# A change to a kernel

A Trainium2 kernel in raw Bass. Each change is traced through the code before it is run; then its result is given, and at the end why.

## The inputs

From the reference program:

~~~python
D_MODEL = 1024
BATCH = 1
SEQ = 256
DEPTH = 2
GRID_W = 64
CTX_LEN = 256
N_MIXERS = 4
N_MOD = 9
BLOCK_Q = 128
ROPE_BASE = 10000.0
EPS = 1e-6
NEG_INF = -1e30
D_FF = 2816
GQA_HEADS = 16
GQA_KV_HEADS = 4
GQA_HEAD_DIM = 64
GQA_WINDOW = 128
DIFF_HEADS = 8
DIFF_HEAD_DIM = 64
HGRN_HEADS = 8
HGRN_KEY_DIM = 128
HGRN_VAL_DIM = D_MODEL // HGRN_HEADS
HGRN_CHUNK = 64
MLA_HEADS = 16
MLA_Q_LORA = 256
MLA_KV_LORA = 256
MLA_NOPE = 64
MLA_ROPE = 32
MLA_V_DIM = 64
RET_HEADS = 4
RET_DK = 128
RET_DV = 128
RET_CHUNK = 128
RET_THETA = 10000.0
DIL_HEADS = 8
DIL_DH = 64
DIL_PATTERNS = ((128, 1), (512, 4), (2048, 16))
DIL_BLOCK = 128
ROPE_THETA = 500000.0
ROT_DIM = DIL_DH // 4
GLA_HEADS = 4
GLA_DK = (D_MODEL // 2) // GLA_HEADS
GLA_DV = D_MODEL // GLA_HEADS
GLA_LOWRANK = 16
GLA_TAU = 16.0
GLA_CHUNK = 64
FFN_HIDDEN = 2816
EVEN_IN = sum(EVEN_SIZES)
EVEN_MIX = RET_HEADS * RET_DV + DIL_HEADS * DIL_DH
GLA_IN = sum(GLA_SIZES)
GLA_MIX = GLA_HEADS * GLA_DV
def setup_inputs(seed=0):
    out = dict(first_inputs(seed))
    for name, value in second_inputs(seed + 1).items():
        if name != "x":
            out[name + "_2"] = value
    return out
def setup_inputs(seed=0):
    import zlib
    import numpy as np
    out = dict(_drawn_inputs(seed))
    spreads = {}
    factors = {'gqa_sinks': 8.0, 'diff_subln_w': 2.794, 'gla_b_a_2': 2.782}
    for name, (base, spread) in spreads.items():
        noise = np.random.default_rng([zlib.crc32(name.encode()), seed]).standard_normal(out[name].shape)
        drawn = base * np.exp(spread * noise) if base else spread * noise
        out[name] = jnp.asarray(drawn.astype(out[name].dtype))
    for name, factor in factors.items():
        out[name] = (out[name] * factor).astype(out[name].dtype)
    return out
~~~

## The kernel

This version passes the check below. Parts that the changes do not touch are left out, as marked.

~~~python
import math
from contextlib import ExitStack
import numpy as np
import concourse.bass as bass
from concourse import mybir
F32 = mybir.dt.float32
F32R = mybir.dt.float32r
U32 = mybir.dt.uint32
ACTF = mybir.ActivationFunctionType
ALU = mybir.AluOpType
AX = mybir.AxisListType
P = 128
S = 256
D = 1024
DT = D // P
# ... lines 16 to 21 left out
H_GQA, KV_GQA, HD = 16, 4, 64
# ... lines 23 to 25 left out
H_GLA, GLA_DV, GLA_C, GLA_R = 4, 256, 64, 16
# ... lines 27 to 37 left out
def rope_angles(kind):
    pos = np.arange(S, dtype=np.float32)
    if kind == "axial":
# ... lines 41 to 43 left out
        return np.tile(ang, (1, 2)).T
# ... lines 45 to 50 left out
    one = np.concatenate([ang, ang, np.zeros((S, 48), np.float32)], -1)
    return np.tile(one, (1, 2)).T
def constants():
    c = {}
    i, j = np.arange(S)[:, None], np.arange(S)[None, :]
    for kind in ("axial", "ret", "dil"):
        ang = rope_angles(kind).astype(np.float32)
        c[f"{kind}_cos"], c[f"{kind}_sin"] = np.cos(ang), np.sin(ang)
    c["axial_rot"] = rope_rotation(64, 16, 64)
    c["ret_rot"] = rope_rotation(128, 64, 128)
    c["dil_rot"] = rope_rotation(16, 8, 64)
    swap = np.zeros((P, P), np.float32)
    swap[np.arange(P), (np.arange(P) + 64) % P] = 1.0
# ... lines 64 to 71 stand in the diff
        count += (dist >= 0) & (dist <= window) & (dist % dil == 0)
    c["dil_mask"] = np.where(count > 0, np.log(np.maximum(count, 1)) * 8.0, NEG).reshape(2, P, S).transpose(1, 0, 2)
    decay = np.zeros((P, H_RET, 384))
    for h in range(H_RET):
        log_g = np.log(1.0 - 2.0 ** (-5.0 - h))
        m = np.where(dist >= 0, np.exp(log_g * np.maximum(dist, 0)), 0.0).T * 128 ** -0.5
# ... lines 78 to 80 left out
    a, b = np.arange(P)[:, None], np.arange(P)[None, :]
    inside = (a // GLA_C == b // GLA_C) & (a <= b)
    c["gla_sum"] = inside / 16.0
    c["gla_mask"] = np.tile(inside, (1, 2)).astype(np.uint32)
    return {k: np.ascontiguousarray(v.astype(v.dtype if v.dtype == np.uint32 else np.float32)) for k, v in c.items()}
COLS = {"norm_w": 48, "final_norm_w": 8, "ada_b": 144, "pre2": 16, "mix2": 16, "post2": 16, "final2": 8,
        "subln": 1, "sinks": 16}
COL_AT = dict(zip(COLS, np.cumsum([0] + list(COLS.values()))[:-1].tolist()))
N_COLS = sum(COLS.values())
class Gemm:
    def __init__(self, kind, iters, k, t, src, rhs=None, ready=None, dst=None, gate=None, hid0=0, i0=0, ada=None):
        self.kind, self.iters, self.k, self.t, self.src, self.rhs, self.ready = kind, iters, k, t, src, rhs, ready
# ... lines 93 to 102 left out
def build(nc, A):
    ctx = ExitStack()
    with ctx:
        def sem(name):
            return ctx.enter_context(nc.semaphore(name))
        def sb(name, shape, dt=F32, stack=ctx):
            return stack.enter_context(nc.sbuf_tensor(name, shape, dt))
        xT = sb("xT", [P, DT, 2 * S])
        XH = sb("XH", [P, DT, 2 * S], F32R)
        XL = sb("XL", [P, DT, 2 * S], F32R)
# ... lines 113 to 119 left out
        cols = sb("cols", [P, N_COLS])
# ... lines 121 to 125 left out
        ident = sb("ident", [P, P])
# ... lines 127 to 135 left out
        def arena(*specs):
            stack = ExitStack()
            got = [sb(n, s, d, stack) for n, s, d in specs]
            stack.close()
            return got
        HH, HL = arena(("HH", [P, FT, 2 * S], F32R), ("HL", [P, FT, 2 * S], F32R))
# ... lines 142 to 151 stand in the diff
            ("d_zero", [P, 1], F32), *rope_t("d"), *att_tiles("d"))
        (r_proj, r_vn, r_o, l_o, r_rt, r_mask, r_dmask, r_sm, r_cos, r_sin, r_rot, l_cos, l_sin, l_rot, *l_att) = arena(
            ("r_proj", [P, 28, S], F32), ("r_vn", [P, 2, 1024], F32), ("r_o", [P, 4, S], F32), ("l_o", [P, 2, 512], F32),
            ("r_rt", [P, 2, S], F32), ("r_mask", [P, 4, 384], F32), ("r_dmask", [P, 2, S], F32),
            ("r_sm", [P, 2, 384], F32), *rope_t("r"), *rope_t("l"), *att_tiles("l"))
        (a_proj, a_vn, a_kn, a_o, a_la, a_zm, a_b, a_el, a_st, a_sm, a_sum, a_mask, a_low, a_w2, a_ba,
         a_wr, a_wh, a_wl) = arena(
            ("a_proj", [P, 24, S], F32), ("a_vn", [P, 2, 1024], F32), ("a_kn", [P, 2, 512], F32),
            ("a_o", [P, 8, S], F32), ("a_la", [P, 2, 512], F32), ("a_zm", [P, 2, 512], F32),
            ("a_b", [P, 4, S], F32), ("a_el", [P, 4, S], F32),
            ("a_st", [P, 2, 3, S], F32), ("a_sm", [P, 2, S], F32), ("a_sum", [P, P], F32), ("a_mask", [P, S], U32),
            ("a_low", [GLA_R, S], F32), ("a_w2", [GLA_R, 512], F32), ("a_ba", [1, 512], F32),
# ... lines 164 to 170 stand in the diff
        ada_rows = sem("ada_rows")
        ada_turned = sem("ada_turned")
        ada_out = sem("ada_out")
        c_high, c_low = sem("c_high"), sem("c_low")
# ... lines 175 to 180 left out
        act_bank = sem("act_bank")
        dve_bank = sem("dve_bank")
# ... lines 183 to 193 left out
        tables = sem("tables")
# ... lines 195 to 201 left out
        def add(g):
# ... lines 203 to 235 left out
        def ffn(n, t, gate, wg, wu, wd, ada=((KH, None),)):
            wg, wu, wd = rows(wg), rows(wu), rows(wd)
            ready, hid0, i0 = (lambda k: (n_low, n["h0"] + k + 1)), state["hid"], 0
            for iters, tile in ada:
                def src(i, kind, b, i0=i0, tile=tile):
# ... lines 241 to 251 left out
        def proj(n, w, iters, t, dst, col0=0):
# ... lines 253 to 261 left out
        mix_out = [sem(f"mix_out{m}") for m in range(4)]
# ... lines 263 to 277 left out
        last = (2 * ADA_TILES - A2) // 4
# ... lines 279 to 306 left out
            return (*after, j + 4 - g.n) if after else None
        following = {id(g): nxt for g, nxt in zip(gemms, gemms[1:] + [None])}
        def res_tile(g, i, b):
            return i * 2 + b // 2 if g.k == KH else i * 4 + b
# ... lines 311 to 329 stand in the diff
                for t in range(2):
                    jobs.append(dict(
                        maps=[(d_q[64 * m:64 * m + 64, h, t * P:(t + 1) * P], d_kv[64 * m:64 * m + 64, h, :]) for m in range(2)],
                        nk=512, mask=d_zero[:, :].to_broadcast([P, 512]), head=None, v=[d_vn[:, j, h * P:(h + 1) * P] for j in range(4)],
                        o=h, t=t, c0=h * P, width=P, last=False))
            return jobs
        def dil_jobs():
            jobs = []
            for h in range(H_DIL):
                qb = 64 * (h % 2)
                for t in range(2):
                    jobs.append(dict(
                        maps=[(r_proj[qb:qb + 64, 16 + h // 2, t * P:(t + 1) * P], r_proj[qb:qb + 64, 20 + h // 2, :])],
                        nk=256, mask=r_dmask[:, t, :], head=None,
# ... lines 344 to 346 left out
        class Att:
            def __init__(self, name, jobs, tiles, cols_o, onat, sink=False, x0=0, out=None, squares=None):
                self.jobs, (self.s, self.p, self.pt, self.small) = jobs, tiles
                self.cols, self.sink, self.onat, self.x0, self.squares = cols_o, sink, onat, x0, squares
                self.scores = sem(f"{name}_scores")
                self.max = sem(f"{name}_max")
                self.exp = sem(f"{name}_exp")
                self.norm = sem(f"{name}_norm")
                self.turned = sem(f"{name}_turned")
                self.pt_ready = sem(f"{name}_pt_ready")
                self.o_done = sem(f"{name}_o_done")
                self.o_read = sem(f"{name}_o_read")
                self.o_turned = sem(f"{name}_o_turned")
                self.o_high = sem(f"{name}_o_high")
                self.o_free = out
# ... lines 362 to 374 stand in the diff
        rope_tmp = {0: g_rt, 1: d_rt, 2: r_rt}
        rot_done = [sem(f"rot_done{m}") for m in range(3)]
        rot_read = [sem(f"rot_read{m}") for m in range(3)]
        roped = [sem(f"roped{m}") for m in range(3)]
        v_turned = [sem(f"v_turned{m}") for m in range(4)]
        v_stored = [sem(f"v_stored{m}") for m in range(4)]
        kswap = sem("kswap")
        kswap_stored = sem("kswap_stored")
        def v_groups(m):
# ... lines 384 to 390 stand in the diff
            if m == 2:
                for t in range(2):
                    for tile0, c0 in ((8, 0), (24, 512)):
                        out.append(([r_proj[:, tile0 + i, t * P:(t + 1) * P] for i in range(4)],
                                    r_vn[:, t, c0:c0 + 512].rearrange("p (g n) -> p g n", g=4)))
            if m == 3:
                for t in range(2):
                    for c0 in (0, 4):
                        out.append(([a_proj[:, 8 + c0 + i, t * P:(t + 1) * P] for i in range(4)],
                                    a_vn[:, t, c0 * P:c0 * P + 512].rearrange("p (g n) -> p g n", g=4)))
# ... lines 401 to 423 left out
        last_proj = {}
        seen = None
        for kind, what in steps:
# ... lines 427 to 430 left out
        consts = {0: [(g_cos, "axial_cos"), (g_sin, "axial_sin"), (g_rot, "axial_rot"), (g_swap, "swap"), (g_mask, "gqa_mask")],
# ... lines 432 to 435 left out
        tables_at = {}
# ... lines 437 to 443 left out
        def _(sp):
            for g in gemms:
                def load(i):
                    for j, (kind, b) in enumerate(g.order):
                        if g.p0 > 0 or not isinstance(i, int):
                            sp.wait_ge(split_done, i * g.n + (g.p0 + j - 3))
                        sp.dma_start(raw[:, j % 4, 0:g.k, :] if kind == "w" else wide(raw, j % 4), g.src(i, kind, b)).then_inc(raw_ready[j % 4], 16)
# ... lines 451 to 454 left out
        def _(pool):
            pool.dma_start(cols[:, :], A["cols"]).then_inc(in_loaded, 16)
            pool.dma_start(csil[:, :, :], A["c_cols"]).then_inc(in_loaded, 16)
            pool.dma_start(ident[:, :], A["ident"]).then_inc(in_loaded, 16)
            pool.dma_start(xT[:, :, :], A["xT"].rearrange("(k p) n -> p k n", p=P)).then_inc(x_loaded, 16)
            def load_tables(m):
                pool.wait_ge(arena_free, turn_before_mix[m])
                for dst, name in consts[m]:
                    if name is None:
                        pool.wait_ge(gs["zero"], 1)
                        pool.dma_start(a_wr[:, :, 0:GLA_R], rows(A["gla_w_in_2"][0])[:, :, 3072:3072 + GLA_R]).then_inc(tables, 16)
                    else:
# ... lines 467 to 475 stand in the diff
            pe.wait_ge(setup_done, 1)
            pe.wait_ge(c_high, 1)
            pe.wait_ge(c_low, 1)
            pe.wait_ge(fold_ready, 1)
# ... lines 480 to 495 left out
            def piece(g, i, j, b, first):
# ... lines 497 to 504 left out
                else:
                    out = bank[b]
                    pe.wait_ge(dve_bank if a else act_bank, 2 * (g.e0 + i) + (1 + b // 2))
# ... lines 508 to 540 left out
            def rotate(m):
                for n, (src, tile, rot, _, _) in enumerate(ropes[m]):
                    if n >= 4:
                        pe.wait_ge(rot_read[m], n - 3)
                    nc.tensor.matmul(bank[n % 4][:, 0:S], rot[:, :], src[:, tile, 0:S], start=True,
                                     stop=True).then_inc(rot_done[m], 1)
# ... lines 547 to 553 left out
            def attention(a):
                jobs, n = a.jobs, len(a.jobs)
                for s in range(n + 5):
                    if s < n:
                        j = jobs[s]
                        if s >= 2:
                            pe.wait_ge(a.max, len(j["maps"]) * (s - 1))
                        for m, (q, k) in enumerate(j["maps"]):
                            nc.tensor.matmul(bank[2 * (s % 2) + m][:, 0:j["nk"]], q, k, start=True,
                                             stop=True).then_inc(a.scores, 1)
                    if 2 <= s < n + 2:
                        j = jobs[s - 2]
                        two = len(j["maps"]) == 2
                        pe.wait_ge(a.norm if two else a.exp, s - 1)
                        if s >= 4:
                            pe.wait_ge(a.pt_ready, s - 3)
                        probs = a.p[:, s % 2, :] if two else a.logits(s - 2)
                        for c in range(j["nk"] // P):
                            last = nc.tensor.transpose(bank[4 + s % 2][:, c * P:(c + 1) * P], probs[:, c * P:(c + 1) * P], ident[:, :])
                        last.then_inc(a.turned, 1)
                    if 3 <= s < n + 3:
                        j = jobs[s - 3]
                        pe.wait_ge(a.pt_ready, s - 2)
                        if s >= 5:
                            pe.wait_ge(a.o_read, s - 4)
                        nk = j["nk"] // P
                        for c in range(nk):
                            last = nc.tensor.matmul(bank[6 + (s - 3) % 2][:, 0:j["width"]], a.pt[:, (s - 3) % 2, c * P:(c + 1) * P],
                                                    j["v"][c], start=(c == 0), stop=(c == nk - 1))
                        last.then_inc(a.o_done, 1)
                    if s >= 5 and jobs[s - 5]["last"]:
                        o = jobs[s - 5]["o"]
                        pe.wait_ge(a.o_read, s - 4)
                        if o >= 2:
                            pe.wait_ge(a.o_free, o - 1)
                        for t in range(a.cols // P):
                            last = nc.tensor.transpose(bank[1 + 2 * (o % 2)][:, t * P:(t + 1) * P],
                                                       a.onat[:, t, o * P:(o + 1) * P], ident[:, :])
                        last.then_inc(a.o_turned, 1)
                if a.squares is None:
                    pe.wait_ge(a.o_free, jobs[-1]["o"] + 1)
            def head_norm(h):
                w = S if h.joined else 2 * S
                def stat(c, src, b, done):
# ... lines 598 to 600 left out
                    else:
                        last = nc.tensor.matmul(bank[b][:, 0:w], ones_e[:, :], src, start=True, stop=True)
                    last.then_inc(done, 1)
                for step in range(h.chunks + 1):
# ... lines 605 to 608 left out
                    if step == 0:
                        continue
                    c = step - 1
                    pe.wait_ge(h.squared, c + 1)
# ... lines 613 to 630 stand in the diff
                pe.wait_ge(lam_prod, 1)
                nc.tensor.matmul(bank[4][:, 0:2], ones_1[0:64, :], d_lw[0:64, 8:10], start=True, stop=True).then_inc(lam_sum, 1)
                rotate(1)
                turn_v(1)
                pe.wait_ge(v_stored[1], 8)
                pe.wait_ge(lam_exp, 1)
                pe.wait_ge(roped[1], len(ropes[1]))
                attention(dif)
                for h in range(H_DIFF):
                    pe.wait_ge(dif_scaled, 1 + h // 4)
                    for t in range(2):
                        c0 = (h % 2) * S + t * P
# ... lines 643 to 645 left out
            def mix2():
                pe.wait_ge(tables, tables_at[2])
# ... lines 648 to 651 left out
                pe.wait_ge(roped[2], len(ropes[2]))
# ... lines 653 to 669 left out
            def mix3():
# ... lines 671 to 684 left out
                for h in range(H_GLA):
                    for t in range(2):
                        c0 = (h % 2) * S + t * P
# ... lines 688 to 697 left out
                for h in range(H_GLA):
# ... lines 699 to 718 left out
                    for e in range(2):
# ... lines 720 to 723 left out
                        for n in range(1, 4):
                            c0 = e * 256 + n * 64
# ... lines 726 to 739 left out
        def _(act):
            count = [0]
            def link(ins):
                count[0] += 1
                ins.then_inc(act_self, 1)
                act.wait_ge(act_self, count[0])
# ... lines 746 to 822 left out
            def attention(a):
                jobs, n = a.jobs, len(a.jobs)
                for s in range(n + 6):
                    if 2 <= s < n + 2:
                        nk = jobs[s - 2]["nk"]
                        act.wait_ge(a.turned, s - 1)
                        nc.scalar.activation(a.pt[:, s % 2, 0:nk], bank[4 + s % 2][:, 0:nk], ACTF.Copy).then_inc(a.pt_ready, 1)
                    if s < n:
                        nm, sm = len(jobs[s]["maps"]), a.small[:, s, :]
                        act.wait_ge(a.max, nm * s + nm)
                        for m in range(nm):
                            last = nc.scalar.activation(a.logits(s, m), a.logits(s, m), ACTF.Exp, bias=sm[:, m:m + 1],
                                                        scale=HD ** -0.5, accum_out=sm[:, 2 + m:3 + m])
                        if a.sink:
                            c = COL_AT["sinks"] + jobs[s]["head"]
                            last = nc.scalar.activation(sm[:, 4:5], cols[:, c:c + 1], ACTF.Exp, bias=sm[:, 0:1])
                        last.then_inc(a.exp, 1)
                    if a.squares is not None and 5 <= s < n + 5:
                        j = jobs[s - 5]
                        act.wait_ge(a.o_read, s - 4)
                        if s >= 13:
                            act.wait_ge(a.squared, s - 12)
                        i = s - 5
                        nc.scalar.activation(sq[:, (i // 4) % 2, (i % 4) * P:(i % 4 + 1) * P], a.onat[:, j["t"], j["c0"]:j["c0"] + P],
                                             ACTF.Square, accum_out=a.squares[:, j["t"] * 8 + j["o"]:j["t"] * 8 + j["o"] + 1]).then_inc(a.squared, 1)
                    if a.squares is None and s >= 6 and jobs[s - 6]["last"]:
                        o = jobs[s - 6]["o"]
                        act.wait_ge(a.o_turned, o + 1)
                        nc.scalar.activation(XH[:, a.x0 + o, 0:a.cols], bank[1 + 2 * (o % 2)][:, 0:a.cols], ACTF.Copy).then_inc(a.o_high, 1)
            def head_norm(h):
                def squares(c):
# ... lines 854 to 856 left out
                    nc.scalar.activation(sq[:, c % 2, :].rearrange("p (e n) -> p e n", e=2), h.data[:, 2 * c:2 * c + 2, :],
                                         ACTF.Square).then_inc(h.squared, 1)
                    src, t0 = h.gate
                    if c >= 2:
                        act.wait_ge(h.gated, c - 1)
                    nc.scalar.activation(sg[:, c % 2, :].rearrange("p (e n) -> p e n", e=2),
                                         src[:, t0 + 2 * c:t0 + 2 * c + 2, :], ACTF.Silu).then_inc(h.sig, 1)
                squares(0)
                for c in range(h.chunks):
# ... lines 866 to 869 left out
                    nc.scalar.activation(tn[:, c % 2, 0:w], bank[2 + c % 2][:, 0:w], ACTF.Sqrt, bias=eps[:, 0:1]).then_inc(h.root, 1)
                    act.wait_ge(h.gated, c + 1)
                    nc.scalar.activation(XH[:, h.x0 + 2 * c:h.x0 + 2 * c + 2, 0:S], h.data[:, 2 * c:2 * c + 2, :],
                                         ACTF.Copy).then_inc(h.high, 1)
            def mix0():
                act.wait_ge(act_bank, 2 * (last_proj[0].e0 + last_proj[0].iters) + 2)
                store_v(0)
# ... lines 877 to 883 stand in the diff
                store_v(1)
                attention(dif)
                act.wait_ge(dif.squared, len(dif.jobs))
                nc.scalar.activation(d_ss[:, :], d_ss[:, :], ACTF.Sqrt, scale=1.0 / P, bias=eps[:, 0:1]).then_inc(dif_root, 1)
                for i in range(4):
                    act.wait_ge(dif_turned, i + 1)
                    nc.scalar.activation(XH[:, 2 * i:2 * i + 2, 0:S], bank[i][:, :].rearrange("p (e n) -> p e n", e=2), ACTF.Copy,
                                         scale=d_lw[:, 0:1]).then_inc(dif_high, 1)
            def mix2():
                store_v(2)
                for h in range(H_RET):
                    act.wait_ge(ret_o, h + 1)
                    nc.scalar.activation(r_o[:, h, :], bank[2 + h % 2][:, 0:256], ACTF.Copy).then_inc(mix_in[2], 1)
                head_norm(hn[2])
                attention(dil)
            def mix3():
                act.wait_ge(gs["low"], 1)
                nc.scalar.activation(a_low[:, :], bank[4][0:GLA_R, 0:S], ACTF.Copy).then_inc(gs["lowc"], 1)
# ... lines 902 to 904 left out
                nc.scalar.activation(a_la[:, :, :], a_la[:, :, :], ACTF.Ln, bias=ones_1[:, 0:1]).then_inc(gs["ln"], 1)
                act.wait_ge(gs["bs"], 1)
                nc.scalar.activation(a_eb[:, :, :], a_b[:, :, :], ACTF.Exp).then_inc(gs["eb"], 1)
                act.wait_ge(gs["bd"], 1)
                nc.scalar.activation(a_en[:, :, :], a_b[:, :, :], ACTF.Exp, scale=-1.0).then_inc(gs["eb"], 1)
                nc.scalar.activation(a_el[:, :, :], a_el[:, :, :], ACTF.Exp).then_inc(gs["el"], 1)
                for t in range(2):
                    act.wait_ge(gs["kturn"], t + 1)
                    nc.scalar.activation(a_kn[:, t, :], bank[6 + t][:, :], ACTF.Copy).then_inc(gs["kstore"], 1)
                for h in range(H_GLA):
                    act.wait_ge(gs["o"], h + 1)
                    nc.scalar.activation(a_o[:, 2 * h:2 * h + 2, :], bank[6 + h % 2][:, :].rearrange("p (e n) -> p e n", e=2),
                                         ACTF.Copy).then_inc(mix_in[3], 1)
# ... lines 918 to 935 left out
        def _(dve):
            count = [0]
            def link(ins):
                count[0] += 1
                ins.then_inc(dve_self, 1)
                dve.wait_ge(dve_self, count[0])
# ... lines 942 to 961 left out
            def ada_store(g, i):
                tile = i * 4 + g.ada
                dve.wait_ge(ada_turned, i + (g.a0 + 1))
                bias = cols[:, bass.ds(tile + ab, 4)].rearrange("p (n o) -> p n o", o=1).to_broadcast([P, 4, 2])
# ... lines 966 to 987 left out
            def body(g, i, after):
                q, t = i * g.n + g.p0, g.t
                down = g.k == KH
                for j, (kind, b) in enumerate(g.order):
# ... lines 992 to 997 left out
                    if g.kind == "up":
                        half = b // 2
# ... lines 1000 to 1008 left out
                    if g.kind == "res" and (b % 2 or not down):
                        dve.wait_ge(piece_done, q + (j + 1))
                        d = res_tile(g, i, b)
                        src = bank[4 + (b // 2 if down else b % 2)]
# ... lines 1013 to 1072 left out
            def rotate(m):
                tmp = rope_tmp[m]
                dve.wait_ge(tables, tables_at[m])
                for n, (src, tile, _, cos, sin) in enumerate(ropes[m]):
                    dve.wait_ge(rot_done[m], n + 1)
                    x = src[:, tile, 0:S]
                    if n >= 2:
                        dve.wait_ge(roped[m], n - 1)
                    nc.vector.tensor_tensor(tmp[:, n % 2, :], bank[n % 4][:, 0:S], sin[:, :], ALU.mult).then_inc(rot_read[m], 1)
                    link(nc.vector.tensor_tensor(x, x, cos[:, :], ALU.mult))
                    nc.vector.tensor_tensor(x, x, tmp[:, n % 2, :], ALU.add).then_inc(roped[m], 1)
            def attention(a):
                jobs, n = a.jobs, len(a.jobs)
                for s in range(n + 7):
                    if 1 <= s <= n:
                        nm, sm, nk = len(jobs[s - 1]["maps"]), a.small[:, s - 1, :], jobs[s - 1]["nk"]
# ... lines 1089 to 1100 left out
                    if 4 <= s < n + 4:
# ... lines 1102 to 1104 left out
                        nc.vector.tensor_scalar(a.onat[:, j["t"], j["c0"]:j["c0"] + j["width"]], bank[6 + (s - 4) % 2][:, 0:j["width"]],
                                                sm[:, 6:7], None, ALU.mult).then_inc(a.o_read, 1)
                    if s < n:
                        j = jobs[s]
                        nm, sm, nk = len(j["maps"]), a.small[:, s, :], j["nk"]
                        if nm == 2 and s >= 2:
                            dve.wait_ge(a.norm, s - 1)
                        if nm == 1 and s >= 4:
                            dve.wait_ge(a.turned, s - 3)
                        for m in range(nm):
                            dve.wait_ge(a.scores, nm * s + m + 1)
# ... lines 1116 to 1118 left out
                            if a.sink:
                                nc.vector.tensor_scalar(sm[:, 0:1], sm[:, 6:7], -HD ** -0.5, g_nsink[:, j["head"]:j["head"] + 1],
                                                        ALU.mult, ALU.min).then_inc(a.max, 1)
                            else:
                                nc.vector.tensor_scalar(sm[:, m:m + 1], sm[:, 6 + m:7 + m], -HD ** -0.5, None, ALU.mult).then_inc(a.max, 1)
                    if a.squares is None and s >= 7 and jobs[s - 7]["last"]:
                        o = jobs[s - 7]["o"]
                        dve.wait_ge(a.o_high, o + 1)
                        nc.vector.tensor_tensor(XL[:, a.x0 + o, 0:a.cols], bank[1 + 2 * (o % 2)][:, 0:a.cols],
                                                XH[:, a.x0 + o, 0:a.cols].bitcast(F32), ALU.subtract).then_inc(a.o_free, 1)
            def head_norm(h):
                def centre(c):
                    d = h.data[:, 2 * c:2 * c + 2, :]
                    dve.wait_ge(h.mean, c + 1)
                    nc.vector.tensor_tensor(d, d, stat_of(h, bank[c % 2][:, :]), ALU.subtract).then_inc(h.centred, 1)
                centre(0)
                for c in range(h.chunks):
# ... lines 1136 to 1140 left out
                    link(nc.vector.tensor_tensor(d, d, sg[:, c % 2, :].rearrange("p (e n) -> p e n", e=2), ALU.mult))
                    dve.wait_ge(h.root, c + 1)
                    link(nc.vector.reciprocal(r, r))
                    nc.vector.tensor_tensor(d, d, stat_of(h, tn[:, c % 2, :]), ALU.mult).then_inc(h.gated, 1)
# ... lines 1145 to 1155 stand in the diff
                nc.vector.tensor_tensor(d_lw[0:64, 8:10], lp[:, :, 0], lp[:, :, 1], ALU.mult).then_inc(lam_prod, 1)
                c = COL_AT["subln"]
                nc.vector.tensor_scalar(d_lw[:, 0:1], cols[:, c:c + 1], 1.0 - LAMBDA_INIT, None, ALU.mult)
                link(nc.vector.memset(d_zero[:, :], 0.0))
                dve.wait_ge(lam_exp, 1)
                link(nc.vector.tensor_tensor(d_lw[:, 13:14], d_lw[:, 11:12], d_lw[:, 10:11], ALU.subtract))
                link(nc.vector.tensor_scalar(d_lw[:, 14:15], d_lw[:, 13:14], -LAMBDA_INIT, None, ALU.add))
                rotate(1)
                attention(dif)
                dve.wait_ge(dif_root, 1)
                link(nc.vector.reciprocal(d_ss[:, :], d_ss[:, :]))
                for half in range(2):
                    o = d_o[:, :, half * 512:half * 512 + 512].rearrange("p t (h n) -> p t h n", h=4)
                    inv = d_ss[:, :].rearrange("p (t h o) -> p t h o", t=2, o=1)[:, :, 4 * half:4 * half + 4, :]
                    nc.vector.tensor_tensor(o, o, inv.to_broadcast([P, 2, 4, P]), ALU.mult).then_inc(dif_scaled, 1)
                for i in range(4):
                    dve.wait_ge(dif_high, i + 1)
                    nc.vector.scalar_tensor_tensor(
                        out=XL[:, 2 * i:2 * i + 2, 0:S], in0=bank[i][:, :].rearrange("p (e n) -> p e n", e=2), scalar=d_lw[:, 0:1],
                        in1=XH[:, 2 * i:2 * i + 2, 0:S].bitcast(F32), op0=ALU.mult, op1=ALU.subtract).then_inc(mix_out[1], 2)
            def mix2():
                rotate(2)
                for h in range(H_RET):
# ... lines 1179 to 1181 left out
                    nc.vector.tensor_tensor(r_sm[:, h % 2, :], bank[h % 2][:, 0:384], r_mask[:, h, :], ALU.mult).then_inc(ret_masked, 1)
                head_norm(hn[2])
                attention(dil)
            def mix3():
                dve.wait_ge(tables, tables_at[3])
                link(nc.vector.tensor_copy(a_wh[:, :, :], a_wr[:, :, :]))
                nc.vector.tensor_tensor(a_wl[:, :, :], a_wr[:, :, :], a_wh[:, :, :].bitcast(F32), ALU.subtract).then_inc(gs["wsplit"], 1)
# ... lines 1189 to 1213 left out
                for h in range(H_GLA):
# ... lines 1215 to 1218 left out
                    for n in range(3):
# ... lines 1220 to 1222 left out
                        else:
                            dve.wait_ge(gs["st"], 3 * h + n)
                            c0 = n * GLA_C + GLA_C - 1
# ... lines 1226 to 1270 left out
~~~

## The check

Each version is built for the chip and then run in the instruction-level simulator with its race detector on. The run must end, and the outputs must be finite and agree with the reference within bounds. A version can fail by a data race, a semaphore race, a deadlock, NaN or inf, wrong values, a read of memory that it has not written, or a refusal by the build. The simulator fills memory that was never written with NaN and refuses most reads of bytes that still belong to an earlier tile. The race detector takes semaphore waits and drains, with what follows from them, as order. Queue order serves between TensorE's matmuls and transposes, except in the row-tile case below; on another engine it does not order a compute instruction's write after an earlier compute instruction's read, whatever the distance. It also counts as data races, when nothing orders them, two engines on one PSUM bank and 32-partition quadrant, reads included; two matmuls from different row tiles of one tiling mode into one bank and quadrant; and two Pool instructions in which different Q7 cores both read or both write the same 16 partitions, the cores being counted from each operand's start partition. A wait on an engine's compute instruction covers its earlier compute instructions. Most reads of SBUF or PSUM bytes last written under another tensor's name are refused, padding included.

## Change 1, to the kernel above

~~~diff
--- before.py
+++ after.py
@@ -64,8 +64,7 @@
     c["swap"] = swap
     c["ident"] = np.eye(P, dtype=np.float32)
     band = np.where(np.abs(i - j) <= 128, 0.0, NEG)
-    full = np.concatenate([band, np.zeros((S, S))], 1)
-    c["gqa_mask"] = full.reshape(2, P, 2 * S).transpose(1, 0, 2)
+    c["gqa_mask"] = np.stack([band[0:P, P:S], band[P:S, 0:P]], 1)
     dist = i - j
     count = np.zeros((S, S))
     for window, dil in ((128, 1), (512, 4), (2048, 16)):
@@ -142,10 +141,14 @@
         att_tiles = lambda n: [(f"{n}_s", [P, 4, 512], F32), (f"{n}_p", [P, 2, 512], F32),
                                (f"{n}_pt", [P, 2, 512], F32), (f"{n}_small", [P, 64, 8], F32)]
         rope_t = lambda n: [(f"{n}_cos", [P, S], F32), (f"{n}_sin", [P, S], F32), (f"{n}_rot", [P, P], F32)]
-        (g_proj, g_ks, g_vn, g_o, g_mask, g_swap, g_rt, g_nsink, g_cos, g_sin, g_rot, *g_att) = arena(
-            ("g_proj", [P, 12, 2 * S], F32), ("g_ks", [P, 2, 2 * S], F32), ("g_vn", [P, 4, 256], F32),
-            ("g_o", [P, 4, 1024], F32), ("g_mask", [P, 2, 512], F32), ("g_swap", [P, P], F32), ("g_rt", [P, 2, S], F32),
-            ("g_nsink", [P, 16], F32), *rope_t("g"), *att_tiles("g"))
+        (g_proj, g_ks, g_vn, g_o, g_mask, g_maskr, g_identr, g_swap, g_rt, g_rc, g_nsink, g_cos, g_sin, g_rot, g_p, g_pt,
+         g_max, g_nm, g_es, g_den) = arena(
+            ("g_proj", [P, 12, 2 * S], F32), ("g_ks", [P, 2, 2 * S], F32), ("g_vn", [P, 4, KV_GQA, HD + 2], F32),
+            ("g_o", [P, 4, 1024], F32), ("g_mask", [P, 2, P], F32), ("g_maskr", [P, 2, P], F32R), ("g_identr", [P, P], F32R),
+            ("g_swap", [P, P], F32), ("g_rt", [P, 2, 2 * S], F32), ("g_rc", [P, 2, 2 * S], F32),
+            ("g_nsink", [P, 16], F32), *rope_t("g"),
+            ("g_p", [P, 2, 2, 512], F32), ("g_pt", [P, 2, 2, 512], F32), ("g_max", [P, 2, 4], F32),
+            ("g_nm", [P, 2, 4], F32), ("g_es", [P, 24, 4], F32), ("g_den", [P, 2, 4], F32))
         (d_q, d_kv, d_vn, d_o, d_ss, d_rt, d_lam, d_lw, d_zero, d_cos, d_sin, d_rot, *d_att) = arena(
             ("d_q", [P, 8, S], F32), ("d_kv", [P, 16, 2 * S], F32), ("d_vn", [P, 4, 1024], F32),
             ("d_o", [P, 2, 1024], F32), ("d_ss", [P, 16], F32), ("d_rt", [P, 2, S], F32), ("d_lam", [64, 4], F32), ("d_lw", [P, 16], F32),
@@ -164,7 +167,8 @@
             ("a_wr", [P, DT, P], F32), ("a_wh", [P, DT, P], F32R), ("a_wl", [P, DT, P], F32R))
         a_eb = a_zm[:, :, :].rearrange("p a (h n) -> p (a h) n", h=2)
         a_en = a_b
-        bank = [ctx.enter_context(nc.psum_tensor(f"bank{i}", [P, 512], F32)) for i in range(8)]
+        psum = ctx.enter_context(nc.psum_tensor("bank", [P, 8, 512], F32))
+        bank = [psum[:, i, :] for i in range(8)]
         in_loaded = sem("in_loaded")
         x_loaded = sem("x_loaded")
         raw_ready = [sem(f"raw_ready{b}") for b in range(4)]
@@ -311,19 +315,24 @@
         def x_ready(n, k):
             g = n["last"]
             return g.r0 + k + 3
-        def gqa_jobs():
-            jobs = []
-            for h in range(H_GQA):
-                kv, qb = h // 4, 64 * (h % 2)
-                ksrc = g_proj[:, 8 + kv // 2, :] if 64 * (kv % 2) == qb else g_ks[:, kv // 2, :]
-                for t in range(4):
-                    keys = (0, 512) if t < 2 else (256, 512)
-                    jobs.append(dict(
-                        maps=[(g_proj[qb:qb + 64, h // 2, t * P:(t + 1) * P], ksrc[qb:qb + 64, keys[0]:keys[1]])],
-                        nk=keys[1] - keys[0], mask=g_mask[:, t, :] if t < 2 else g_mask[:, 0, 256:512], head=h,
-                        v=[g_vn[:, keys[0] // P + j, kv * 64:kv * 64 + 64] for j in range((keys[1] - keys[0]) // P)],
-                        o=h // 2, t=t, c0=h * 64, width=64, last=(h % 2 == 1 and t == 3)))
-            return jobs
+        G_JOBS = [(p, t) for p in range(H_GQA // 2) for t in range(3)]
+        def gqa_q(p, m, t):
+            return g_proj[64 * m:64 * m + 64, p, t * P:(t + 1) * P]
+        def gqa_k(p, m):
+            kv = p // 2
+            return (g_proj[:, 8 + kv // 2, :] if kv % 2 == m else g_ks[:, kv // 2, :])[64 * m:64 * m + 64, :]
+        def gqa_logits(s):
+            b = 2 * (s % 2)
+            if G_JOBS[s][1] == 2:
+                return psum[:, b:b + 2, :].rearrange("p m (t n) -> p m t n", t=2)
+            return psum[:, b:b + 2, :].rearrange("p m (t n) -> p m t n", t=1)
+        def gqa_small(tile, s):
+            return tile[:, s % 2, 0:4] if G_JOBS[s][1] == 2 else tile[:, s % 2, 0:2]
+        def gqa_out(s):
+            n = 4 if G_JOBS[s][1] == 2 else 2
+            return bank[6 + s % 2][:, 0:n * (HD + 2)].rearrange("p (j d) -> p j d", d=HD + 2)
+        g_sem = {n: sem("gqa_" + n) for n in ("consts", "vones", "roped_cos", "scores", "nm", "es_in", "exp", "es", "turned", "pt",
+                                              "o_done", "o_read", "x_turned", "x_high")}
         def diff_jobs():
             jobs = []
             for h in range(H_DIFF):
@@ -362,13 +371,12 @@
                 self.squared = sem(f"{name}_squared")
             def logits(self, s, m=0):
                 return self.s[:, (2 * (s % 2) + m) if len(self.jobs[s]["maps"]) == 2 else s % 4, 0:self.jobs[s]["nk"]]
-        gqa = Att("gqa", gqa_jobs(), g_att, 512, g_o, sink=True, out=mix_out[0])
         dif = Att("dif", diff_jobs(), d_att, 256, d_o, squares=d_ss)
         dil = Att("dil", dil_jobs(), l_att, 256, l_o, x0=4, out=dil_out)
         dif_root, dif_scaled = sem("subln_root"), sem("subln_scaled")
         dif_turned, dif_high = sem("subln_turned"), sem("subln_high")
         ropes = {
-            0: [(g_proj, n, g_rot, g_cos, g_sin) for n in (8, 9, 0, 1, 2, 3, 4, 5, 6, 7)],
+            0: [(g_proj, n, g_rot, g_cos, g_sin) for n in (8, 0, 2, 4, 6)],
             1: [(d_kv, n, d_rot, d_cos, d_sin) for n in range(8)] + [(d_q, n, d_rot, d_cos, d_sin) for n in range(8)],
             2: [(r_proj, n, r_rot, r_cos, r_sin) for n in range(8)] + [(r_proj, n, l_rot, l_cos, l_sin) for n in range(16, 24)],
         }
@@ -384,7 +392,7 @@
             out = []
             if m == 0:
                 for i in range(2):
-                    out.append(([g_proj[:, 10 + i, t * P:(t + 1) * P] for t in range(4)], g_vn[:, :, i * P:(i + 1) * P]))
+                    out.append(([g_proj[:, 10 + i, t * P:(t + 1) * P] for t in range(4)], g_vn[:, :, 2 * i:2 * i + 2, 0:HD]))
             if m == 1:
                 for i in range(8):
                     out.append(([d_kv[:, 8 + i, t * P:(t + 1) * P] for t in range(4)], d_vn[:, :, i * P:(i + 1) * P]))
@@ -467,9 +475,21 @@
                         src = A[name]
                         d = dst[tuple([slice(None)] * len(dst.shape))]
                         pool.dma_start(d, src).then_inc(tables, 16)
+            def gqa_cos():
+                pool.wait_ge(tables, tables_at[0])
+                pool.wait_ge(act_bank, 2 * (last_proj[0].e0 + last_proj[0].iters) + 2)
+                pool.wait_ge(dve_bank, 2 * (last_proj[0].e0 + last_proj[0].iters) + 2)
+                for n, (src, tile, _, cos, _) in enumerate(ropes[0]):
+                    if n >= 2:
+                        pool.wait_ge(roped[0], n - 1)
+                    nc.gpsimd.tensor_tensor(g_rc[:, n % 2, :].rearrange("p (e n) -> p e n", e=2), src[:, tile:tile + 2, 0:S],
+                                            cos[:, :].rearrange("p (o n) -> p o n", o=1).to_broadcast([P, 2, S]),
+                                            ALU.mult).then_inc(g_sem["roped_cos"], 1)
             for kind, what in steps:
                 if kind == "mix_start":
                     load_tables(what)
+                if kind == "mix" and what == 0:
+                    gqa_cos()
             pool.wait_ge(tables, tables_at[3])
         @block.tensor
         def _(pe):
@@ -613,18 +633,82 @@
                     if c >= 2:
                         pe.wait_ge(h.gated, c - 1)
                     stat(c, sq[:, c % 2, :].rearrange("p (e n) -> p e n", e=2), 2 + c % 2, h.var)
+            def gqa_scores(s):
+                p, t = G_JOBS[s]
+                if s >= 2:
+                    pe.wait_ge(g_sem["exp"], s - 1)
+                for m in range(2):
+                    b = bank[2 * (s % 2) + m]
+                    if t < 2:
+                        last = nc.tensor.matmul(b, gqa_q(p, m, t), gqa_k(p, m), start=True, stop=False)
+                    else:
+                        for c in range(2):
+                            last = nc.tensor.matmul(b[:, c * S:(c + 1) * S], gqa_q(p, m, 2 + c), gqa_k(p, m)[:, S:2 * S],
+                                                    start=True, stop=True)
+                if t < 2:
+                    for m in range(2):
+                        c0 = P if t == 0 else 0
+                        last = nc.tensor.matmul(bank[2 * (s % 2) + m][:, c0:c0 + P], g_identr[:, :], g_maskr[:, t, :],
+                                                start=False, stop=True)
+                last.then_inc(g_sem["scores"], 1)
+            def gqa_turn(s):
+                pe.wait_ge(g_sem["exp"], s + 1)
+                if s >= 1:
+                    pe.wait_ge(g_sem["pt"], s)
+                if s >= 5 and s % 3 == 2:
+                    pe.wait_ge(mix_out[0], (s - 5) // 3 + 1)
+                for m in range(2):
+                    for c in range(4):
+                        last = nc.tensor.transpose(bank[4 + m][:, c * P:(c + 1) * P], g_p[:, s % 2, m, c * P:(c + 1) * P], ident[:, :])
+                last.then_inc(g_sem["turned"], 1)
+            def gqa_values(s):
+                p, t = G_JOBS[s]
+                pe.wait_ge(g_sem["pt"], s + 1)
+                if s >= 2:
+                    pe.wait_ge(g_sem["o_read"], s - 1)
+                o = gqa_out(s)
+                for m in range(2):
+                    for half in range(2 if t == 2 else 1):
+                        n = 2 if t == 2 else 4
+                        for c in range(n):
+                            last = nc.tensor.matmul(o[:, m * (2 if t == 2 else 1) + half, :],
+                                                    g_pt[:, s % 2, m, (half * 2 + c) * P:(half * 2 + c + 1) * P],
+                                                    g_vn[:, 2 + c if t == 2 else c, p // 2, :], start=(c == 0), stop=(c == n - 1))
+                last.then_inc(g_sem["o_done"], 1)
+            def gqa_pair_out(p):
+                pe.wait_ge(g_sem["o_read"], 3 * p + 3)
+                pe.wait_ge(g_sem["pt"], min(3 * p + 5, len(G_JOBS)))
+                for t in range(4):
+                    last = nc.tensor.transpose(bank[4][:, t * P:(t + 1) * P], g_o[:, t, p * P:(p + 1) * P], ident[:, :])
+                last.then_inc(g_sem["x_turned"], 1)
             def mix0():
                 pe.wait_ge(tables, tables_at[0])
                 banks_free(last_proj[0])
-                rotate(0)
+                for n, (src, tile, rot, _, _) in enumerate(ropes[0]):
+                    if n >= 4:
+                        pe.wait_ge(rot_read[0], n - 3)
+                    nc.tensor.matmul(bank[n % 4].rearrange("p (e n) -> p e n", e=2), rot[:, :], src[:, tile:tile + 2, 0:S], start=True,
+                                     stop=True).then_inc(rot_done[0], 1)
                 turn_v(0)
                 for i in range(2):
-                    pe.wait_ge(roped[0], i + 1)
+                    pe.wait_ge(roped[0], 1)
                     nc.tensor.matmul(bank[4 + i][:, :], g_swap[:, :], g_proj[:, 8 + i, :], start=True, stop=True).then_inc(kswap, 1)
                 pe.wait_ge(kswap_stored, 2)
                 pe.wait_ge(v_stored[0], 2)
+                pe.wait_ge(g_sem["consts"], 3)
                 pe.wait_ge(roped[0], len(ropes[0]))
-                attention(gqa)
+                n = len(G_JOBS)
+                for s in range(n + 4):
+                    if s < n:
+                        gqa_scores(s)
+                    if s >= 7 and s % 3 == 1:
+                        gqa_pair_out((s - 7) // 3)
+                    if 2 <= s < n + 2:
+                        gqa_turn(s - 2)
+                    if 3 <= s < n + 3:
+                        gqa_values(s - 3)
+                gqa_pair_out(H_GQA // 2 - 1)
+                pe.wait_ge(mix_out[0], H_GQA // 2)
             def mix1():
                 pe.wait_ge(tables, tables_at[1])
                 banks_free(last_proj[1])
@@ -877,7 +961,35 @@
                 for i in range(2):
                     act.wait_ge(kswap, i + 1)
                     nc.scalar.activation(g_ks[:, i, :], bank[4 + i][:, :], ACTF.Copy).then_inc(kswap_stored, 1)
-                attention(gqa)
+                n = len(G_JOBS)
+                for s in range(n + 4):
+                    if s >= 7 and s % 3 == 1:
+                        pair_high((s - 7) // 3)
+                    if 2 <= s < n + 2:
+                        act.wait_ge(g_sem["turned"], s - 1)
+                        if s >= 4:
+                            act.wait_ge(g_sem["o_done"], s - 3)
+                        nc.scalar.activation(g_pt[:, s % 2, :, :], psum[:, 4:6, :], ACTF.Copy).then_inc(g_sem["pt"], 1)
+                    if s < n:
+                        logits, nm = gqa_logits(s), gqa_small(g_nm, s)
+                        parts = 2 if G_JOBS[s][1] == 2 else 1
+                        p = g_p[:, s % 2, :, :].rearrange("p m (t n) -> p m t n", t=parts)
+                        act.wait_ge(g_sem["nm"], s + 1)
+                        if s >= 2:
+                            act.wait_ge(g_sem["turned"], s - 1)
+                        for m in range(2):
+                            for c in range(parts):
+                                i = m * parts + c
+                                last = nc.scalar.activation(p[:, m, c, :], logits[:, m, c, :], ACTF.Exp, bias=nm[:, i:i + 1],
+                                                            scale=HD ** -0.5)
+                        last.then_inc(g_sem["exp"], 1)
+                        act.wait_ge(g_sem["es_in"], s + 1)
+                        es = g_es[:, s, 0:2 * parts]
+                        nc.scalar.activation(es, es, ACTF.Exp).then_inc(g_sem["es"], 1)
+                pair_high(H_GQA // 2 - 1)
+            def pair_high(p):
+                act.wait_ge(g_sem["x_turned"], p + 1)
+                nc.scalar.activation(XH[:, p, :], bank[4][:, :], ACTF.Copy).then_inc(g_sem["x_high"], 1)
             def mix1():
                 act.wait_ge(lam_sum, 1)
                 nc.scalar.activation(d_lw[:, 10:12], bank[4][:, 0:2], ACTF.Exp).then_inc(lam_exp, 1)
@@ -1145,11 +1257,71 @@
                     dve.wait_ge(h.high, c + 1)
                     nc.vector.tensor_tensor(XL[:, h.x0 + 2 * c:h.x0 + 2 * c + 2, 0:S], d,
                                             XH[:, h.x0 + 2 * c:h.x0 + 2 * c + 2, 0:S].bitcast(F32), ALU.subtract).then_inc(h.out, 2)
+            def gqa_max(s):
+                p, t = G_JOBS[s]
+                n = 2 if t == 2 else 1
+                logits, mx, nm = gqa_logits(s), gqa_small(g_max, s), gqa_small(g_nm, s)
+                c = COL_AT["sinks"] + 2 * p
+                nsink = g_nsink[:, 2 * p:2 * p + 2].rearrange("p (h o) -> p h o", o=1).to_broadcast([P, 2, n])
+                sink = cols[:, c:c + 2].rearrange("p (h o) -> p h o", o=1).to_broadcast([P, 2, n])
+                dve.wait_ge(g_sem["scores"], s + 1)
+                if s >= 2:
+                    dve.wait_ge(g_sem["exp"], s - 1)
+                link(nc.vector.tensor_reduce(mx.rearrange("p (m t) -> p m t", m=2), logits, AX.X, ALU.max))
+                nc.vector.scalar_tensor_tensor(out=nm.rearrange("p (m t) -> p m t", m=2), in0=mx.rearrange("p (m t) -> p m t", m=2),
+                                               scalar=-HD ** -0.5, in1=nsink, op0=ALU.mult, op1=ALU.min).then_inc(g_sem["nm"], 1)
+                dve.wait_ge(g_sem["nm"], s + 1)
+                nc.vector.tensor_tensor(g_es[:, s, 0:2 * n].rearrange("p (m t) -> p m t", m=2), nm.rearrange("p (m t) -> p m t", m=2),
+                                        sink, ALU.add).then_inc(g_sem["es_in"], 1)
+            def gqa_normal(s):
+                p, t = G_JOBS[s]
+                n = 4 if t == 2 else 2
+                o, den, es = gqa_out(s), gqa_small(g_den, s), g_es[:, s, 0:n]
+                dve.wait_ge(g_sem["o_done"], s + 1)
+                dve.wait_ge(g_sem["es"], s + 1)
+                link(nc.vector.tensor_tensor(den, o[:, :, HD:HD + 1].rearrange("p j o -> p (j o)"), es, ALU.add))
+                link(nc.vector.reciprocal(den, den))
+                if t == 2:
+                    for m in range(2):
+                        last = nc.vector.tensor_tensor(
+                            g_o[:, 2:4, (2 * p + m) * HD:(2 * p + m + 1) * HD], o[:, 2 * m:2 * m + 2, 0:HD],
+                            den[:, 2 * m:2 * m + 2].rearrange("p (j o) -> p j o", o=1).to_broadcast([P, 2, HD]), ALU.mult)
+                else:
+                    last = nc.vector.tensor_tensor(
+                        g_o[:, t, 2 * p * HD:(2 * p + 2) * HD].rearrange("p (j d) -> p j d", d=HD), o[:, :, 0:HD],
+                        den.rearrange("p (j o) -> p j o", o=1).to_broadcast([P, 2, HD]), ALU.mult)
+                last.then_inc(g_sem["o_read"], 1)
+            def gqa_pair_low(p):
+                dve.wait_ge(g_sem["x_high"], p + 1)
+                nc.vector.tensor_tensor(XL[:, p, :], bank[4][:, :], XH[:, p, :].bitcast(F32), ALU.subtract).then_inc(mix_out[0], 1)
             def mix0():
+                dve.wait_ge(tables, tables_at[0])
+                nc.vector.memset(g_vn[:, :, :, HD:HD + 2], 1.0).then_inc(g_sem["consts"], 1)
+                nc.vector.tensor_copy(g_maskr[:, :, :], g_mask[:, :, :]).then_inc(g_sem["consts"], 1)
+                nc.vector.tensor_copy(g_identr[:, :], ident[:, :]).then_inc(g_sem["consts"], 1)
                 c = COL_AT["sinks"]
-                rotate(0)
                 link(nc.vector.tensor_scalar(g_nsink[:, :], cols[:, c:c + 16], -1.0, None, ALU.mult))
-                attention(gqa)
+                for n, (src, tile, _, _, sin) in enumerate(ropes[0]):
+                    dve.wait_ge(rot_done[0], n + 1)
+                    if n >= 2:
+                        dve.wait_ge(roped[0], n - 1)
+                    rt = g_rt[:, n % 2, :].rearrange("p (e n) -> p e n", e=2)
+                    nc.vector.tensor_tensor(rt, bank[n % 4].rearrange("p (e n) -> p e n", e=2),
+                                            sin[:, :].rearrange("p (o n) -> p o n", o=1).to_broadcast([P, 2, S]),
+                                            ALU.mult).then_inc(rot_read[0], 1)
+                    dve.wait_ge(rot_read[0], n + 1)
+                    dve.wait_ge(g_sem["roped_cos"], n + 1)
+                    nc.vector.tensor_tensor(src[:, tile:tile + 2, 0:S], rt, g_rc[:, n % 2, :].rearrange("p (e n) -> p e n", e=2),
+                                            ALU.add).then_inc(roped[0], 1)
+                n = len(G_JOBS)
+                for s in range(n + 4):
+                    if s < n:
+                        gqa_max(s)
+                    if s >= 7 and s % 3 == 1:
+                        gqa_pair_low((s - 7) // 3)
+                    if 4 <= s < n + 4:
+                        gqa_normal(s - 4)
+                gqa_pair_low(H_GQA // 2 - 1)
             def mix1():
                 dve.wait_ge(tables, tables_at[1])
                 lp = d_lam[:, :].rearrange("p (a b) -> p a b", b=2)
~~~

### Trace

1. Hunks in order.
- `constants`: `gqa_mask` becomes [128,2,128].
- Arena: `g_vn` becomes [P,4,4,66]. New are `g_maskr` and `g_identr` (F32R), `g_rc`, `g_max`, `g_nm`, `g_es`, `g_den`. `g_rt`, `g_p` and `g_pt` double.
- PSUM: one tensor `[P, 8, 512]`, with `bank[i]` now a view.
- `gqa_jobs` becomes 24 jobs (p,t), with 14 semaphores in `g_sem`. The `gqa` Att, with its 11, goes.
- `ropes[0]` becomes five pairs of tiles, and `v_groups(0)` has a 4-D destination.
- Pool gains `gqa_cos`. PE, ACT and DVE each get a new `mix0`.

2. Space. The old g arena adds to 76864 bytes. The new one is 24576+4096+4224+16384+1024+1024+512+512+4096+4096+64+2560+8192+8192+480 = 80032. HH and HL share the overlay: `FT` is 2816/128 = 22 by the reference program, so they take 2·22·512·4 = 90112 bytes. The high-water mark does not move. PSUM is 8·2 KiB, exactly its size.

3. Mask. Formerly t=0 and t=1 added the band on keys 0..255 and zero beyond. For t=0 and keys 0..127 the distance is at most 127, so it is zero; only keys 128..255 need `band[0:P, P:S]`. The new code writes at `c0 = P if t == 0 else 0`, which fits both. The matmul gives identity.T @ mask, so the rows are queries. NEG's definition is left out; any finite value times 0 stays 0.

4. Does `start=False` add or overwrite? The first matmul, `start=True`, covers all 512 columns of the bank and sets the bits; the mask then adds onto 128 of them. For t=2, two `start=True` matmuls fill halves of a bank and nothing accumulates later. The Trainium skill's PSUM page says the flag clears bits, not data, so the first half survives.

5. Row tiles. m=0 uses rows 0..63 into banks 0 and 2, m=1 rows 64..127 into banks 1 and 3. No bank meets both 64-row tiles. Mask and value matmuls use all 128 rows, another tiling mode.

6. Rope. Trip n=0: PE multiplies tiles 8,9 into bank 0 while Pool multiplies the same source by cos into `g_rc[:,0]`; both only read. DVE waits `rot_done` 1, writes `g_rt`, waits `rot_read` 1 and `roped_cos` 1, then overwrites the source. Both readers are finished. Trip n=2: Pool waits `roped` 1 before reusing slot 0, and DVE likewise. Trip n=4: PE waits `rot_read` 1 before bank 0. Pool operands are all SBUF starting at partition 0, so each Q7 core keeps its own partitions. Could Pool read g_proj early? It waits `act_bank` and `dve_bank` at `2 * (e0 + iters) + 2`, the form `piece` uses for both engines. The semantics of the evacuating lines are left out.

7. kswap waits `roped` 1, which now covers tiles 8 and 9. Scores wait `roped` 5, which also frees banks 0..3 from DVE's reads.

8. First reads of new buffers. The `g_vn` ones columns, `g_maskr` and `g_identr` come from DVE with three `consts` increments; PE waits for 3. The other `g_vn` columns come from `store_v`, with `v_stored` 2. Does `store_v` take a [P,4,2,64] destination where it had [P,4,128]? Its lines are left out; element counts agree, 512 each. That stays a build risk not decided here.

9. Scores to exp. At s=2 PE waits `exp` 1, so job 0's banks are read; exp follows `nm`, which follows the linked reduce, so DVE is done as well. `g_nm` slot 0 at s=2: ACT's read is covered by `exp` 1; the DVE read by the `es_in` add of job 0 is covered by the link on the later reduce, since a wait on an instruction covers earlier ones. `g_max` is covered by the same link. `g_es` has a slot per job. `g_p` slot reuse waits `turned` s-1, meaning job s-2 is transposed.

10. Transposes. Turn u waits `exp` u+1 and `pt` u, so banks 4 and 5 are empty. `g_pt` reuse on ACT at loop s waits `o_done` s-3, that is, values of job s-4, same parity. Values u wait `o_read` u-1, freeing bank 6+u%2.

11. Bank 4 sharing. Loop s=10, p=1: `gqa_pair_out(1)` waits `o_read` 6 and `pt` 8, so turn 7, the last issued, has been copied. It fills bank 4, ACT reads, DVE reads after `x_high` 2 and increments `mix_out[0]` to 2. Turn 8 follows in that trip and waits (8-5)//3+1 = 2. The last pair, p=7, waits `pt` min(26,24) = 24. `mix_out[0]` ends at 8, as before.

12. Deadlock? At loop 7, PE issues scores 7 (needs `exp` 6, ACT loop 5), then pair 0 needs `o_read` 3. That is DVE loop 6, which needs `o_done` 3 from PE loop 5 and `es` 3 from ACT loop 2. It also needs `pt` 5, at ACT loop 6, from turn 4 in PE loop 6. ACT loop 7 begins with `pair_high(0)`. DVE loop 7 does `gqa_max(7)`, whose scores were issued before the pair, then `gqa_pair_low(0)`, releasing turn 5. The tail loops 24..27 drop scores only and normalise jobs 20..23. No cycle.

13. Values. Job t=2, group j = 2m+half reads probability blocks half*2+c against V tiles 2+c; DVE sends groups 2m, 2m+1 to query tiles 2,3. Column 64 holds the row sum, to which exp(sink+nm) is added, as in softmax with a sink. `den` reuse is ordered by intervening links. Each DVE instruction has one PSUM input.

14. Build points. `rearrange("p j o -> p (j o)")` joins a stride-66 dimension to one of size 1, which is expressible as a single step; whether the builder accepts it is not shown. `pair_high` is defined after `mix0` but before it can be called. Semaphores grow by 14-11 = 3; the total cannot be formed.

15. Weighing. No printed line gives a race, a cycle or a wrong number. The riskiest new access is the reuse of bank 4 by pair transposes between turns, closed by `pe.wait_ge(mix_out[0], (s - 5) // 3 + 1)` with the `pt` wait in `gqa_pair_out`. Remaining doubt is a build refusal at the 4-D V store or the size-1 merge. The forecast is a pass.

Verdict before the run: it passes the check (chance of passing: 75 in 100).

### Result

The version passed the check. It also gave the right result on a Trainium2 chip.

## Why change 1 passed

A near version deadlocked:

~~~text
DeadlockException: Deadlock detected!
simulate(): machine quiescent with 21 timeline(s) still parked — deadlock:
  Core 0: PE waits for DVE, DVE waits for PE.
  The program has branches, so an instruction said to be still to come may never run.
  Core 0: PE is stuck at I-2463 (Matmult, kernel.py:662): mix_out0 (Sem133) is 0 and must be >= 1. DVE I-14053 (TensorTensor, kernel.py:1296) would add 1, but comes 25 instructions after I-14010, where DVE is stuck; 8 more instructions would add to it.
  Core 0: DVE is stuck at I-14010 (EventSemaphore, just before kernel.py:1270): gqa_s
~~~

From that version to this one (the hunks that bear on the fault; one other is left out):

~~~diff
--- before.py
+++ after.py
@@ -656,6 +656,6 @@
                 if s >= 1:
                     pe.wait_ge(g_sem["pt"], s)
-                if s >= 3 and s % 3 == 0:
-                    pe.wait_ge(mix_out[0], s // 3)
+                if s >= 5 and s % 3 == 2:
+                    pe.wait_ge(mix_out[0], (s - 5) // 3 + 1)
                 for m in range(2):
                     for c in range(4):
@@ -678,5 +678,5 @@
             def gqa_pair_out(p):
                 pe.wait_ge(g_sem["o_read"], 3 * p + 3)
-                pe.wait_ge(g_sem["pt"], 3 * p + 3)
+                pe.wait_ge(g_sem["pt"], min(3 * p + 5, len(G_JOBS)))
                 for t in range(4):
                     last = nc.tensor.transpose(bank[4][:, t * P:(t + 1) * P], g_o[:, t, p * P:(p + 1) * P], ident[:, :])
@@ -963,5 +963,7 @@
                     nc.scalar.activation(g_ks[:, i, :], bank[4 + i][:, :], ACTF.Copy).then_inc(kswap_stored, 1)
                 n = len(G_JOBS)
-                for s in range(n + 6):
+                for s in range(n + 4):
+                    if s >= 7 and s % 3 == 1:
+                        pair_high((s - 7) // 3)
                     if 2 <= s < n + 2:
                         act.wait_ge(g_sem["turned"], s - 1)
@@ -985,6 +987,4 @@
                         es = g_es[:, s, 0:2 * parts]
                         nc.scalar.activation(es, es, ACTF.Exp).then_inc(g_sem["es"], 1)
-                    if s >= 5 and (s - 5) % 3 == 2:
-                        pair_high((s - 5) // 3)
                 pair_high(H_GQA // 2 - 1)
             def pair_high(p):
@@ -1315,11 +1315,11 @@
                                             ALU.add).then_inc(roped[0], 1)
                 n = len(G_JOBS)
-                for s in range(n + 7):
+                for s in range(n + 4):
                     if s < n:
                         gqa_max(s)
+                    if s >= 7 and s % 3 == 1:
+                        gqa_pair_low((s - 7) // 3)
                     if 4 <= s < n + 4:
                         gqa_normal(s - 4)
-                    if s >= 6 and (s - 6) % 3 == 2:
-                        gqa_pair_low((s - 6) // 3)
                 gqa_pair_low(H_GQA // 2 - 1)
             def mix1():
~~~

Bank 4 is shared: `gqa_turn` puts transposes of probabilities there, and `gqa_pair_out` puts a finished pair there for `pair_high` and `gqa_pair_low`. The order of those visits is where it could most easily break.

In the passing version pair 0 goes out at PE loop 7, before turn 5 of that loop. Its `pt` wait of 5 covers turn 4's copy. Turn 5 is the first to wait for `mix_out[0]` 1. ACT runs `pair_high(0)` at the head of loop 7, before waiting for `turned` 6. DVE runs `gqa_pair_low(0)` straight after `gqa_max(7)`, whose scores PE has already issued. Nothing needed lies behind the wait.

The near version put the wait at turn 3, while `gqa_pair_out(0)`, which waits for `o_read` 3, came behind it on the same queue: with the PE loop as printed in change 1 (the diff above does not show that loop), turn 3 is in PE loop 5 and pair 0 in loop 7. The message fits: PE is stuck with `mix_out0` at 0, and DVE likely at `gqa_max(6)`, whose scores come at PE loop 6 (the name is cut at `gqa_s`). Moving only the wait would not do (not run): ACT's `pair_high(0)` stood after `turned` 6, and DVE's `gqa_pair_low(0)` after `gqa_max(8)`.

The rule, from code and message: an engine cannot wait for something that depends on its own later instruction.

The trace in hindsight. The forecast was right. Step 12 decided it with step 11: they run loops 7 and 10 across PE, ACT and DVE and show pair before turn.

Step 12 is false in "drop scores only": turns end after loop 25 and values after loop 26. No wait is affected. Step 13 is false in "Each DVE instruction has one PSUM input": the `nm` and `es_in` instructions have none; at most one is right.

Steps 6 and 8 rested partly on left-out lines (bank evacuation, `store_v`), and step 2 took `FT` from the reference. The result settles the build doubts of steps 8 and 14 for this build: the 4-D V store and the size-1 merge were accepted.

To carry over. When two uses of one PSUM bank are interleaved in a software pipeline, check for each wait that the increment it needs does not depend on an instruction later in the same engine's queue, and check the order on every engine in the chain.
